# A change to a kernel

A Trainium2 kernel in raw Bass. Each change is traced through the code before it is run; then its result is given, and at the end why.

## The inputs

From the reference program:

~~~python
D_MODEL = 1024
BATCH = 1
SEQ = 256
DEPTH = 2
MEM_LEN = 256
MIX_WIDTH = D_MODEL
HG_WIDTH = MIX_WIDTH // 2
HG_HEADS = 4
HG_DK = HG_WIDTH // HG_HEADS
HG_DV = HG_WIDTH // HG_HEADS
HG_CHUNK = 64
ATT_WIDTH = MIX_WIDTH - HG_WIDTH
ATT_HEADS = 8
ATT_DH = ATT_WIDTH // ATT_HEADS
DILATED_PATTERNS = ((128, 1), (512, 4), (2048, 16))
ROPE_THETA = 10000.0
X_HEADS = 4
X_DH = D_MODEL // X_HEADS
N_GROUPS = 4
EXPERTS_PER_GROUP = 4
N_EXPERTS = N_GROUPS * EXPERTS_PER_GROUP
TOP_K_IN_GROUP = 2
EXPERT_FF = 512
NORM_EPS = 1e-6
IN_PROJ_WIDTH = 4 * HG_WIDTH + 3 * ATT_WIDTH
IN_SPLITS = (HG_WIDTH, 2 * HG_WIDTH, 3 * HG_WIDTH, 4 * HG_WIDTH,
             4 * HG_WIDTH + ATT_WIDTH, 4 * HG_WIDTH + 2 * ATT_WIDTH)
kernel_name = 'hybrid_hgrn2_dilated_attn_hmoe'
F32 = jnp.float32
_drawn_inputs = setup_inputs
def setup_inputs(seed: int = 0) -> dict:
    key = jax.random.key(seed)
    ks = jax.random.split(key, 24)
    def w(k, shape, fan_in):
        return jax.random.normal(k, shape, F32) * (fan_in ** -0.5)
    def gain(k, shape):
        return 1.0 + 0.02 * jax.random.normal(k, shape, F32)
    return {
        'x': jax.random.normal(ks[0], (BATCH, SEQ, D_MODEL), F32),
        'mem': jax.random.normal(ks[1], (BATCH, MEM_LEN, D_MODEL), F32),
        'positions': (jnp.arange(SEQ, dtype=jnp.int32)[None, :]
                      + jax.random.randint(ks[2], (BATCH, 1), 0, 4096, dtype=jnp.int32)),
        'norm_mix': gain(ks[3], (DEPTH, D_MODEL)),
        'w_in': w(ks[4], (DEPTH, D_MODEL, IN_PROJ_WIDTH), D_MODEL),
        'hg_lower_bounds': 1.0 + 0.1 * jax.random.normal(ks[5], (DEPTH, HG_WIDTH), F32),
        'hg_out_norm': gain(ks[6], (DEPTH, HG_WIDTH)),
        'w_out': w(ks[7], (DEPTH, MIX_WIDTH, D_MODEL), MIX_WIDTH),
        'norm_cross': gain(ks[8], (DEPTH, D_MODEL)),
        'norm_mem': gain(ks[9], (DEPTH, D_MODEL)),
        'wq_x': w(ks[10], (DEPTH, D_MODEL, D_MODEL), D_MODEL),
        'wkv_x': w(ks[11], (DEPTH, D_MODEL, 2 * D_MODEL), D_MODEL),
        'wo_x': w(ks[12], (DEPTH, D_MODEL, D_MODEL), D_MODEL),
        'norm_ffn': gain(ks[13], (DEPTH, D_MODEL)),
        'w_router_group': w(ks[14], (DEPTH, D_MODEL, N_GROUPS), D_MODEL),
        'w_router_expert': w(ks[15], (DEPTH, D_MODEL, N_EXPERTS), D_MODEL),
        'w_gate': w(ks[16], (DEPTH, N_EXPERTS, D_MODEL, EXPERT_FF), D_MODEL),
        'w_up': w(ks[17], (DEPTH, N_EXPERTS, D_MODEL, EXPERT_FF), D_MODEL),
        'w_down': w(ks[18], (DEPTH, N_EXPERTS, EXPERT_FF, D_MODEL), EXPERT_FF),
        'norm_final': gain(ks[19], (D_MODEL,)),
    }
def setup_inputs(seed=0):
    import zlib
    import numpy as np
    out = dict(_drawn_inputs(seed))
    spreads = {}
    factors = {'norm_cross': 4.041, 'norm_mem': 3.051, 'norm_final': 2.844}
    for name, (base, spread) in spreads.items():
        noise = np.random.default_rng([zlib.crc32(name.encode()), seed]).standard_normal(out[name].shape)
        drawn = base * np.exp(spread * noise) if base else spread * noise
        out[name] = __import__('jax').numpy.asarray(drawn.astype(out[name].dtype))
    for name, factor in factors.items():
        out[name] = (out[name] * factor).astype(out[name].dtype)
    return out
~~~

## The kernel

This version passes the check below. Parts that the changes do not touch are left out, as marked.

~~~python
import math
from contextlib import ExitStack
import numpy as np
import concourse.bass as bass
from concourse import mybir
P = 128
ALU = mybir.AluOpType
ACT = mybir.ActivationFunctionType
F32 = mybir.dt.float32
I32 = mybir.dt.int32
BF16 = mybir.dt.bfloat16
AX = mybir.AxisListType.X
D = 1024
C = D // P
T = 256
M = T // P
DEPTH = 2
HG_HEADS = 4
ATT_HEADS = 8
# ... lines 20 to 25 left out
W = 512
# ... lines 27 to 38 left out
TOP, HALF, QUARTER = 7, P // 2, P // 4
# ... lines 40 to 43 left out
def job_list():
# ... lines 45 to 48 left out
    for j, some in enumerate(BETWEEN):
# ... lines 50 to 68 left out
NTH = {n: sum(w == EMPTIER[n] for _, w in JOBS[:i + 1]) for i, (n, _) in enumerate(JOBS)}
# ... lines 70 to 74 left out
    bank_of, before, free, begun = {}, {}, [(i % 8, None) for i in range(1, 9)], set()
# ... lines 76 to 95 left out
def unit_places():
    order = []
    for layer in range(DEPTH):
# ... lines 99 to 105 left out
        order += [(layer, key, more.get(j % n)) for j, key in enumerate(EXPERT_UNITS)]
# ... lines 107 to 121 left out
OUT_BANK = ((4, 7), (5, 6))
# ... lines 123 to 127 left out
def out_order(p):
    return [(n, m) for n in range(2) for m in range(M)] if p + 1 < PAIRS else [(n, m) for m in range(M) for n in range(2)]
def put_off(layer, p):
    return p + 1 < PAIRS and (layer + 1 < DEPTH or p < PAIRS // 2)
def rows_first(layer, p):
    return not put_off(layer, p - 1) if p else layer + 1 < DEPTH
def routed_counts(layer):
    names = [(0, "first0"), (0, "first1"), (0, "half")]
    for p in range(PAIRS):
        names += [(p, "gate"), (p, "up")]
        if p and put_off(layer, p - 1):
            names += [(p - 1, f"out{n}{m}") for n, m in out_order(p - 1)]
        acts = [(p, "act0"), (p, "act1")]
        rows = [(p, "rows0"), (p, "rows1")] if p + 1 < PAIRS else []
        names += (rows + acts if rows_first(layer, p) else acts + rows) + [(p, "weights"), (p, "down0"), (p, "down1")]
        if not put_off(layer, p):
            names += [(p, f"out{n}{m}") for n, m in out_order(p)]
    return {name: i + 1 for i, name in enumerate(names)}
EVACUATIONS = 5
ROUTED = [routed_counts(layer) for layer in range(DEPTH)]
# ... lines 148 to 154 left out
def trunk(nc, x_in, mem_in, pos_in, inv_in, gains_in, og_in, w_mix, w_router, w_experts, nf_in, out):
    ctx = ExitStack()
    with ctx:
        def sb(name, shape, dt=F32):
            return ctx.enter_context(nc.sbuf_tensor(name, shape, dt))
        def sem(name):
            return ctx.enter_context(nc.semaphore(name))
        ring = sb("ring", [P, SLOTS, 4096])
        x = sb("x", [P, M, D])
        xs = sb("xs", [P, M, D])
        hT = sb("hT", [P, C, T])
        keys = sb("keys", [P, 2, C, T])
        memT, KT = keys[:, 0, :, :], keys[:, 1, :, :]
        late = sb("late", [P, 4 * M * W])
        hi = late[:, 0:M * W].rearrange("p (m n) -> p m n", m=M)
        gg = late[:, M * W:2 * M * W].rearrange("p (m n) -> p m n", m=M)
        rot = sb("rot", [P, 4 * W])
        av = late[:, 3 * M * W:].rearrange("p (m n) -> p m n", m=M)
        work = sb("work", [P, 4, HG_HEADS * T])
        S = late[:, 2 * M * W:3 * M * W].rearrange("p (m a t) -> p m a t", m=M, a=HG_HEADS)
        PT = sb("PT", [P, 3, ATT_HEADS, P])
        S01 = PT[:, 2, 0:HG_HEADS, :]
        PT0 = PT[:, 0:2, :, :].rearrange("p a (h m) t -> p (a h) m t", m=M)
        PT1 = PT[:, 2, :, :]
        Vx = sb("Vx", [P, M, D])
        lev = sb("lev", [P, 8, P])
        bias0 = sb("bias0", [P, P])
        bias10 = sb("bias10", [P, P])
        ident = sb("ident", [P, P])
        columns = sb("columns", [P, P], BF16)
        gains = sb("gains", [P, DEPTH, 40])
        og = sb("og", [P, W])
# ... lines 187 to 193 stand in the diff
        ones = sb("ones", [P, P], BF16)
        chosen = sb("chosen", [P, M, N_EXPERTS], BF16)
        Q = work[:, 0, :].rearrange("p (a t) -> p a t", a=HG_HEADS)
        K = work[:, 1, :].rearrange("p (a t) -> p a t", a=HG_HEADS)
        F = work[:, 2, :].rearrange("p (a t) -> p a t", a=HG_HEADS)
        TOT = work[:, 3, :].rearrange("p (a t) -> p a t", a=HG_HEADS)
        E = work[:, :, :].rearrange("p a b -> p (a b)")
        attT = xs[:, :, :].rearrange("p a (g t) -> p (a g) t", t=T)
        QxT = rot[:, :].rearrange("p (n t) -> p n t", t=T)
        Px = work[:, 0:2, :].rearrange("p m (h s) -> p m h s", s=T)
        PTx = PT[:, 0:2, :, :].rearrange("p a (h m) t -> p a h m t", m=M)
        ss = sm[:, 0:2]
        rstd = sm[:, 2:4]
        hss = sm[:, 4:12].rearrange("p (m h) -> p m h", m=M)
        hrs = sm[:, 12:20].rearrange("p (m h) -> p m h", m=M)
        nmx = sm[:, 20:36]
        den = sm[:, 36:52]
        xmx = sm[:, 52:60].rearrange("p (m h) -> p m h", m=M)
        xden = sm[:, 60:68].rearrange("p (m h) -> p m h", m=M)
        xrd = sm[:, 68:76].rearrange("p (m h) -> p m h", m=M)
        expo = sm[:, 76:84]
        mss = sm[:, 84:86]
        mrs = sm[:, 86:88]
        msq = sm[:, 88:96]
        posf = sm[:, 96:98]
        ss2 = sm[:, 98:102]
        sq = rot[:, 0:D]
        banks = [ctx.enter_context(nc.psum_tensor(f"bank{i}", [P, W], F32)) for i in range(8)]
        loaded = [[sem(f"loaded{s}_{half}") for half in range(2)] for s in range(SLOTS + 3)]
        last_loaded = [[sem(f"last_loaded{s}_{c}") for c in range(4)] for s in range(2, 6)]
# ... lines 224 to 250 left out
        rot_done = sem("rot_done")
        gate_exp = sem("gate_exp")
        memg_done = sem("memg_done")
        max_done = sem("max_done")
        e_done = sem("e_done")
        shares_done = sem("shares_done")
        hsq_done = sem("hsq_done")
        hms_done = sem("hms_done")
        hrs_done = sem("hrs_done")
        y_done = sem("y_done")
        xmax_done = sem("xmax_done")
        px_scaled = sem("px_scaled")
        lexp_done = sem("lexp_done")
        lmax_done = sem("lmax_done")
        chosen_done = sem("chosen_done")
        flag_done = sem("flag_done")
        slots_read = sem("slots_read")
        x_done = sem("x_done")
        def per_layer(name):
            return [sem(f"{name}{l}") for l in range(DEPTH)]
        d_jobs = per_layer("d_jobs")
        d_gexp = per_layer("d_gexp")
        d_act = per_layer("d_act")
        d_actT = per_layer("d_actT")
        d_added = per_layer("d_added")
        d_chain = per_layer("d_chain")
        r_jobs = per_layer("r_jobs")
        r_hot = per_layer("r_hot")
        r_first = per_layer("r_first")
        r_rowsT = per_layer("r_rowsT")
        r_gexp = per_layer("r_gexp")
# ... lines 282 to 287 stand in the diff
        r_sent = per_layer("r_sent")
        r_loaded = [[sem(f"r_loaded{l}_{q}") for q in range(2)] for l in range(DEPTH)]
        dve_chain, pool_chain, act_chain = sem("dve_chain"), sem("pool_chain"), sem("act_chain")
        fin_done, out_done = sem("fin_done"), sem("out_done")
        def bank(name):
            return banks[BANK[name]]
        def wait_job(eng, L, name):
            eng.wait_ge(job_done, L * NJ + NAMES.index(name) + 1)
        def wait_emptied(eng, L, name):
            who = EMPTIER[name]
            eng.wait_ge(empt[who], L * EMPTIED[who] + NTH[name])
        def slot_view(slot):
            if slot < SLOTS:
                return ring[:, slot, :]
            return {LATE: late[:, :], KEYS: keys[:, :, :, :].rearrange("p a c t -> p (a c t)"), WORK: E}[slot]
        def unit(name, L=0):
            return slot_view(PLACES[L, name][0]).rearrange("p (c n) -> p c n", c=C)
        def wait_loaded(eng, L, key, half):
            slot, nth, _ = PLACES[L, key]
            eng.wait_ge(loaded[slot][half], 16 * nth)
        def wait_free(eng, L, key, half=1):
            slot, _, had = PLACES[L, key]
            if had is None or slot >= SLOTS and had[0] != L:
                if slot >= SLOTS:
                    wait_job(eng, L, {LATE: "ap1", KEYS: "sx11", WORK: "pt11"}[slot])
                return
            l, old = had
            if isinstance(old, tuple):
                first = (3 * PAIRS + 1) * l + 1
                eng.wait_ge(slots_read, first + (0 if half == 0 and old in ((0, 0), (0, 1)) else 3 * old[0] + old[1] // 2 + 1))
# ... lines 318 to 329 left out
        kv_unit = late[:, 0:C * W].rearrange("p (c n) -> p c n", c=C)
# ... lines 331 to 350 left out
        actT = rot[:, 0:W].rearrange("p (c t) -> p c t", c=4)
        HALF_PI = float(np.pi / 2)
        ngmx = wsm[:, 40:42]
        gsum = wsm[:, 42:44]
        gmax = wsm[:, 182:184]
        lexp = wsm[:, 44:52].rearrange("p (m n) -> p m n", m=M)
        e2 = wsm[:, 52:54]
        pad8 = wsm[:, 56:72].rearrange("p (m n) -> p m n", m=M)
        top8 = wsm[:, 72:88].rearrange("p (m n) -> p m n", m=M)
        idx8 = wsm[:, 88:104].rearrange("p (m n) -> p m n", m=M)
        oneg = wsm[:, 104:112].rearrange("p (m n) -> p m n", m=M)
        elog = wsm[:, 112:144].rearrange("p (m n) -> p m n", m=M)
        idxf = wsm[:, 144:160].rearrange("p (m n) -> p m n", m=M)
        io16 = wsm[:, 160:176]
        minus_rstd = wsm[:, 54:56]
        slotf = wsm[:, 216:220].rearrange("p (m k) -> p m k", m=M)
        sloti = wsm[:, 220:224].bitcast(I32)
        base16 = wsm[:, 224:240]
        mostf = wsm[:, 240:241]
        most = wsm[:, 241:242].bitcast(I32)
        top16 = wsm[:, 242:258]
        one2 = PT[:, 1, 0, 0:64].rearrange("p (m k n) -> p m k n", m=M, k=2)
        pick = PT[:, 1, 0, 64:128].rearrange("p (m k n) -> p m k n", m=M, k=2)
        rank = PT[:, 1, 1, 0:32].rearrange("p (m n) -> p m n", m=M)
        by_slot = nc.dram_tensor("by_slot", (N_EXPERTS * CAP, D), F32, kind="Internal").ap()
        rowsT = [hT[:, :, 0:P], hT[:, :, P:T]]
        def rows_T_of(p):
            return rowsT[p % 2] if p else PT[:, 2, :, :]
        rows = [rot[:, 0:D], rot[:, D:2 * D]]
        ract_of = [spare[:, 0, 0:W] for spare in spare_of]
        rexp_of = [spare[:, 1, 0:W] for spare in spare_of]
        ractT_of = [spare[:, 0, W:D].rearrange("p (c t) -> p c t", c=4) for spare in spare_of]
        yrows = PT[:, 2, :, :].rearrange("p h t -> p (h t)")
# ... lines 384 to 389 stand in the diff
        sc2 = wsm[:, 180:182]
        one1 = wsm[:, 184:216].rearrange("p (m n) -> p m n", m=M)
        def either_way(eng, L, routed, dense, routed_first=None, routed_last=None, dense_first=None, dense_last=None):
            eng.wait_ge(flag_done, L + 1)
            fullest = eng.value_load(most[0:1, 0:1], min_val=0, max_val=T)
            with eng.If(fullest > CAP):
                if dense_first:
                    dense_first()
                for p in range(PAIRS):
                    dense(p)
                if dense_last:
                    dense_last()
            with eng.Else():
                if routed_first:
                    routed_first()
                for p in range(PAIRS):
                    routed(p)
                if routed_last:
                    routed_last()
        block = ctx.enter_context(nc.Block())
        @block.sync
        def _(sp):
            for m in range(M):
                sp.dma_start(E[:, m * D:(m + 1) * D], mem_in[m * P:(m + 1) * P, :]).then_inc(mem_loaded[m], 16)
            def load_half(slot, src, half):
                n = C * W // 2
                sp.dma_start(slot_view(slot)[:, half * n:(half + 1) * n], src[:, half * n:(half + 1) * n]).then_inc(loaded[slot][half], 16)
            def load(slot, src):
                for half in range(2):
                    load_half(slot, src, half)
            for L in range(DEPTH):
                for u, name in enumerate(UNITS):
# ... lines 422 to 430 left out
                for i, key in enumerate(EXPERT_UNITS):
# ... lines 432 to 439 left out
                    elif last(L) and key[0] >= PAIRS // 2:
# ... lines 441 to 449 left out
                        else:
                            for c in range(4):
                                for each in two:
                                    part = slice(c * D, (c + 1) * D)
                                    sp.dma_start(slot_view(PLACES[L, each][0])[:, part], expert(*each)[:, part]).then_inc(last_loaded[each[1] - 2][c], 16)
# ... lines 455 to 458 left out
        def _(pe):
# ... lines 460 to 470 left out
            def transposes(L, name, src, rows=P):
                b = open_bank(L, name)
                for k, s in enumerate(src):
# ... lines 474 to 515 left out
            for m in range(M):
                pe.wait_ge(mem_scaled, m + 1)
                for c2 in range(2):
                    b = banks[4 + 2 * m + c2]
                    for k, s in enumerate(by_columns(memrow, m, c2)):
# ... lines 521 to 523 left out
            def layers_from(L, sums_read=None):
# ... lines 525 to 549 left out
                def seventh(name):
                    rows_at, sums_at, weights, weights_at = {
# ... lines 552 to 564 left out
                    for c in range(4):
                        last = nc.tensor.matmul(b[:, :], rows_at[:, c, :], weights[:, c, :], start=(c == 0), stop=(c == 3))
# ... lines 567 to 569 left out
                for j, some in enumerate(BETWEEN):
# ... lines 571 to 578 left out
                    if j == TOP:
# ... lines 580 to 582 left out
                        for a in range(HG_HEADS):
                            for m, b in enumerate(tops):
# ... lines 585 to 605 left out
                for w, name in enumerate(("qT", "kT")):
                    for m in range(M):
                        pe.wait_ge(rot_done, 4 * L + 2 * w + m + 1)
                        rr = rot[:, (2 * w + m) * W:(2 * w + m + 1) * W]
# ... lines 610 to 628 left out
                def two_scores(k):
# ... lines 630 to 632 left out
                    for i, h in enumerate(even):
                        g = h // 2
                        for u, b in enumerate(held_banks):
# ... lines 636 to 692 left out
                for i, (n, m) in enumerate(outputs):
# ... lines 694 to 700 left out
                def q_seventh(name):
                    rows_at, sums_at, weights, weights_at = {
# ... lines 703 to 714 left out
                    for n in range(4):
                        for c in range(4):
                            last = nc.tensor.matmul(b[:, n * P:(n + 1) * P], weights[:, c, n * P:(n + 1) * P], rows_at[:, c, :],
# ... lines 718 to 757 left out
                def p_seventh(name, chunks=range(4)):
                    rows_at, sums_at, weights, weights_at = {
# ... lines 760 to 772 left out
                    for c in chunks:
                        last = nc.tensor.matmul(b[:, :], rows_at[:, c, :], weights[:, c, :], start=(name not in ONTO and c == 0),
# ... lines 775 to 782 left out
                def logits(m):
# ... lines 784 to 786 left out
                    for c in range(C):
                        if c % 4 == 0:
                            wait_emptied(pe, L, f"t5_{m}{c // 4}")
                        for i in range(2):
                            part = slice(HALF * i, HALF * (i + 1))
                            last = nc.tensor.matmul(b[part, 0:NR], hT[:, c, m * P + HALF * i:m * P + HALF * (i + 1)], router[:, c, :],
# ... lines 793 to 852 left out
                def routed_job(last):
                    last.then_inc(r_jobs[L], 1)
                def gate_up(p):
                    for g in range(2):
                        for c in range(C):
                            if g == 0 and c % 4 == 0:
                                pe.wait_ge(r_rowsT[L], 2 * p + 1 + c // 4)
                            for b2 in range(2):
                                if c % 2 == 0:
                                    fill(p, 2 * g + b2, (c // 2,))
                                w = expert_unit(p, 2 * g + b2)[:, c * W:(c + 1) * W]
                                last = nc.tensor.matmul(banks[2 + g][b2 * CAP:(b2 + 1) * CAP, :], rows_T_of(p)[:, c, b2 * CAP:(b2 + 1) * CAP],
                                                        w, start=(c == 0), stop=(c == C - 1))
                            if p == 0 and g == 0 and c == C // 2 - 1:
                                routed_job(last)
                        routed_job(last)
                pe.wait_ge(flag_done, L + 1)
                fullest = pe.value_load(most[0:1, 0:1], min_val=0, max_val=T)
                pe.wait_ge(r_hot[L], 1)
                pe.wait_ge(normed, 6 * L + 6)
                for c2 in range(2):
                    routed_job(gather(1, c2))
                if L + 1 < DEPTH:
                    pe.wait_ge(kv_emptied, 8 + ROUTER_KV)
                gate_up(0)
                def rows_transposes(p, c2):
                    if c2 == 0:
                        pe.wait_ge(r_loaded[L][p % 2], 16 * ((p + 1) // 2))
                        if L + 1 < DEPTH:
                            pe.wait_ge(kv_emptied, 8 + min(p - 2 + ROUTER_KV, LOOP_KV - 1) + 1 if p > 1 else 8 + ROUTER_KV)
                    for k in range(4):
# ... lines 884 to 889 stand in the diff
                                                    start=True, stop=True))
                def turned(p):
                    def next_rows():
                        if p + 1 < PAIRS:
                            rows_transposes(p + 1, 0)
                            rows_transposes(p + 1, 1)
                    if rows_first(L, p):
                        next_rows()
                    if p:
                        pe.wait_ge(r_added[L], 4 * p + 1)
                    for half in range(2):
                        pe.wait_ge(r_act[L], 2 * p + 1 + half)
                        for k in range(2):
                            at = (2 * half + k) * P
                            last = nc.tensor.transpose(banks[ACT_BANK[half]][:, k * P:(k + 1) * P], ract_of[L][:, at:at + P], ident[:, :])
                        routed_job(last)
                    if not rows_first(L, p):
                        next_rows()
                    pe.wait_ge(r_hot[L], p + 2)
                    if p:
                        pe.wait_ge(r_added[L], 4 * p + 4)
                    for m in range(M):
                        last = nc.tensor.transpose(banks[7][:, m * P:(m + 1) * P], gated[:, m, :], ident[:, :])
                    routed_job(last)
                def down(p):
                    by_chunk = L + 1 == DEPTH and p + 1 == PAIRS
                    for n, c in [(n, c) for c in range(4) for n in range(2)] if by_chunk else [(n, c) for n in range(2) for c in range(4)]:
                        if n == 0 and c % 2 == 0:
                            pe.wait_ge(r_evac[L], EVACUATIONS * p + 1 + c // 2)
                        for b2 in range(2):
                            if n == 0:
                                fill(p, 4 + b2, (c,))
                            w = expert_unit(p, 4 + b2)[:, c * D + n * W:c * D + (n + 1) * W]
                            last = nc.tensor.matmul(banks[5 + n][b2 * CAP:(b2 + 1) * CAP, :], ractT_of[L][:, c, b2 * CAP:(b2 + 1) * CAP],
                                                    w, start=(c == 0), stop=(c == 3))
                        if c == 3:
                            routed_job(last)
                def routed(p):
                    if p:
                        gate_up(p)
                    if p and put_off(L, p - 1):
# ... lines 931 to 936 left out
                    if not put_off(L, p):
                        to_tokens(p)
                def dense(p):
                    n4 = 4 * p + 4
                    for b2 in range(2):
# ... lines 942 to 951 left out
                        for m in range(M):
# ... lines 953 to 961 left out
                            for n in range(2):
                                pe.wait_ge(d_added[L], 2 * n4 + 4 * b2 + 2 * m)
                                for c in range(4):
                                    last = nc.tensor.matmul(banks[5 + n][:, :], actT[:, c, :], w[:, c, n * W:(n + 1) * W],
# ... lines 966 to 984 left out
        def _(act):
# ... lines 986 to 990 left out
            for m in range(M):
                act.wait_ge(mem_loaded[m], 16)
                nc.scalar.activation(sq, E[:, m * D:(m + 1) * D], ACT.Square, accum_out=mss[:, m:m + 1]).then_inc(mem_sq, 1)
                act.wait_ge(mem_sq, m + 1)
            for m in range(M):
                for c2 in range(2):
                    act.wait_ge(mem_gained, 2 * m + c2 + 1)
                    nc.scalar.activation(memT[:, 4 * c2:4 * c2 + 4, m * P:(m + 1) * P],
                                         banks[4 + 2 * m + c2][:, :].rearrange("p (c t) -> p c t", c=4), ACT.Copy).then_inc(mem_kept, 1)
# ... lines 1000 to 1010 left out
            def squares(count, ready=None):
                for m in range(M):
                    if ready:
                        wait_emptied(act, L, ready[m])
                    nc.scalar.activation(sq, x[:, m, :], ACT.Square, accum_out=ss[:, m:m + 1]).then_inc(sq_done, 1)
                    act.wait_ge(sq_done, count + m + 1)
            def squares_of_sums(l):
                for m in range(M):
                    for n in range(2):
                        act.wait_ge(x_done, 4 * l + 2 * m + n + 1)
                        k = 2 * m + n
                        last = nc.scalar.activation(rot[:, k * W:(k + 1) * W], x[:, m, n * W:(n + 1) * W], ACT.Square, accum_out=ss2[:, k:k + 1])
                    last.then_inc(sq_done, 1)
                act.wait_ge(sq_done, 6 * (l + 1) + M)
            for L in range(DEPTH):
# ... lines 1026 to 1028 left out
                def empty(name, dst, func=ACT.Copy, scale=1.0, view=None):
                    wait_job(act, L, name)
                    src = bank(name)[:, :] if view is None else view
                    nc.scalar.activation(dst, src, func, scale=scale).then_inc(empt["A"], 1)
                def halves(name):
                    return bank(name)[:, :].rearrange("p (a t) -> p a t", a=2)
                def empty_kv(l, j, b):
# ... lines 1036 to 1038 left out
                    else:
                        dst, src = Vx[:, j % 2, ((j - 4) // 2) * W:((j - 4) // 2 + 1) * W], b[:, :]
                    nc.scalar.activation(dst, src, ACT.Copy).then_inc(kv_emptied, 1)
                def load_kv(u):
                    act.dma_start(late[:, 0:C * W], w_mix[L + 1, u, :, :]).then_inc(kv_loaded, 16)
# ... lines 1044 to 1060 left out
                nc.scalar.activation(hi[:, 1, :], bank("m1")[:, :], ACT.Copy)
                empty("m1", hi[:, 0, :])
                for m in range(M):
                    wait_job(act, L, f"hg{m}")
                    nc.scalar.activation(gg[:, m, :], bank(f"hg{m}")[:, :], ACT.Exp, scale=-1.0).then_inc(gate_exp, 1)
                for w, name in enumerate(("qT", "kT")):
                    for m in range(M):
                        empty(f"{name}{m}", attT[:, 4 * w:4 * w + 4, m * P:(m + 1) * P], scale=(DH ** -0.5 if w == 0 else 1.0),
                              view=bank(f"{name}{m}")[:, :].rearrange("p (g t) -> p g t", t=P))
                for m in range(M):
                    wait_job(act, L, f"hp{m}")
                    nc.scalar.activation(rot[:, m * W:(m + 1) * W], bank(f"hp{m}")[:, :], ACT.Square).then_inc(hsq_done, 1)
# ... lines 1073 to 1076 left out
                for k, (m, heads) in enumerate(SCORES):
                    act.wait_ge(max_done, 6 * L + k + 1)
                    n = (m + 1) * P
                    for h in heads:
                        e = E[:, m * D + h * n:m * D + (h + 1) * n]
                        last = nc.scalar.activation(e, e, ACT.Exp, bias=nmx[:, at:at + 1], accum_out=den[:, at:at + 1])
# ... lines 1083 to 1096 left out
                for k, (g, m) in enumerate(SX_ORDER):
# ... lines 1098 to 1100 left out
                    for i in range(2):
                        h = 2 * g + i
                        last = nc.scalar.activation(Px[:, m, h, :], bank(f"sx{g}{m}")[:, i * T:(i + 1) * T], ACT.Exp,
                                                    bias=xmx[:, m, h:h + 1], scale=X_DH ** -0.5, accum_out=xden[:, m, h:h + 1])
# ... lines 1105 to 1107 left out
                squares(6 * L + 4, ("p_4", "p_3"))
                act.wait_ge(lmax_done, 2 * L + 1)
                for m in range(M):
                    last = nc.scalar.activation(lexp[:, m, :], pad8[:, m, 0:N_GROUPS], ACT.Exp, bias=ngmx[:, m:m + 1],
                                                scale=rstd[:, m:m + 1], accum_out=gsum[:, m:m + 1])
                last.then_inc(lexp_done, 1)
                act.wait_ge(lmax_done, 2 * L + 2)
                for m in range(M):
                    last = nc.scalar.activation(e2[:, m:m + 1], e2[:, m:m + 1], ACT.Exp, scale=rstd[:, m:m + 1])
                last.then_inc(lexp_done, 1)
                if L + 1 < DEPTH:
                    for i in range(ROUTER_KV):
                        next_kv(i, banks[BANK[f"router_kv{i}"]])
                def load_rows(p):
                    act.dma_start(rows[p % 2], by_slot[p * P:(p + 1) * P, :]).then_inc(r_loaded[L][p % 2], 16)
                def units_read(p, name):
                    act.wait_ge(r_jobs[L], ROUTED[L][p, name])
                    act.sem_inc(slots_read, 1)
                def routed(p):
                    if p == 0:
                        act.wait_ge(r_sent[L], 16 * 2 * M)
                        load_rows(1)
                        units_read(p, "half")
                    units_read(p, "gate")
                    nc.scalar.activation(rexp_of[L], banks[2][:, :], ACT.Exp, scale=-1.0).then_inc(r_gexp[L], 1)
                    if p == 0:
                        load_rows(2)
                    units_read(p, "up")
                    for half in range(2):
                        act.wait_ge(r_jobs[L], ROUTED[L][p, f"act{half}"])
# ... lines 1138 to 1150 stand in the diff
                    n4 = 4 * p + 4
                    for b2 in range(2):
                        for m in range(M):
                            act.wait_ge(d_jobs[L], DENSE_JOBS * p + 10 * b2 + m + 1)
                            act.wait_ge(d_act[L], n4 + 2 * b2)
                            nc.scalar.activation(gexp_of[L][:, m, :], banks[m][:, :], ACT.Exp, scale=minus_rstd[:, m:m + 1]).then_inc(d_gexp[L], 1)
                        for m in range(M):
                            act.wait_ge(d_jobs[L], DENSE_JOBS * p + 10 * b2 + 4 + 3 * m + 1)
                            nc.scalar.activation(actT[:, :, :], banks[4][:, :].rearrange("p (c t) -> p c t", c=4), ACT.Copy)\
                              .then_inc(d_actT[L], 1)
                def dense_last():
                    if L + 1 < DEPTH:
                        for j in range(ROUTER_KV, LOOP_KV):
                            next_kv(j, banks[j])
                either_way(act, L, routed, dense, None, None, None, dense_last)
            squares_of_sums(DEPTH - 1)
            for m in range(M):
                for n in range(2):
                    act.wait_ge(fin_done, 2 * m + n + 1)
                    act.dma_start(out[m * P:(m + 1) * P, n * W:(n + 1) * W], xs[:, m, n * W:(n + 1) * W]).then_inc(out_done, 16)
            act.wait_ge(out_done, 16 * 2 * M)
        @block.gpsimd
        def _(pool):
            chain = Chain(pool, pool_chain)
            link = chain.link
            nc.gpsimd.memset(sm[:, :], 0.0).then_inc(zeroed, 1)
            pool.wait_ge(zeroed, 1)
            nc.gpsimd.iota(PT[:, 0, 0, :].bitcast(I32), pattern=[[1, P]], base=P, channel_multiplier=-1)
            nc.gpsimd.iota(PT[:, 1, 0, :].bitcast(I32), pattern=[[1, P]], base=0, channel_multiplier=0)
            nc.gpsimd.iota(PT[:, 1, 1, :].bitcast(I32), pattern=[[0, P]], base=0, channel_multiplier=1).then_inc(iota_done, 1)
# ... lines 1181 to 1186 left out
            nc.gpsimd.affine_select(out=ident[:, :], in_=ident[:, :], compare_op=ALU.not_equal, fill=1.0, base=0,
# ... lines 1188 to 1203 left out
            for L in range(DEPTH):
# ... lines 1205 to 1223 left out
                weight_sums(minus(t1, b12, b11, ALU.subtract))
                pool.wait_ge(weight_sum, 7 * L + 1)
                weight_sums(minus(t2, b22, t1, ALU.subtract))
                pool.wait_ge(weight_sum, 7 * L + 2)
                weight_sums(minus(b12, b22, b12, ALU.subtract))
# ... lines 1229 to 1236 left out
                for j in range(7):
# ... lines 1238 to 1246 left out
                    if 1 <= j <= 4:
                        wait_job(pool, L, "m1")
                        weight_sums(minus(b11[:, j - 1, :], b21[:, j - 1, :], t2[:, j - 1, :], ALU.subtract))
# ... lines 1250 to 1268 left out
        def _(dve):
# ... lines 1270 to 1292 left out
            V.tensor_tensor(ex[0], lb[0], mx, ALU.subtract)
            V.tensor_tensor(ex[1], lb[1], mx, ALU.subtract).then_inc(lb_max, 1)
# ... lines 1295 to 1307 left out
            for table, shift in ((red, 0.25), (ang, 0.0)):
                link(V.tensor_scalar(turns, ang, 1.0 / two_pi, shift, ALU.mult, ALU.add))
                link(V.tensor_scalar(turns, turns, MAGIC, None, ALU.add))
                link(V.tensor_scalar(turns, turns, MAGIC, None, ALU.subtract))
# ... lines 1312 to 1320 left out
            dif, fi, pi = (PT[:, 0, 0, :].bitcast(I32), PT[:, 1, 0, :].bitcast(I32), PT[:, 1, 1, :].bitcast(I32))
            tmp = PT[:, 2, 0, :].bitcast(I32)
            ge, le, m4, m16 = (PT[:, 2, k, :] for k in range(1, 5))
# ... lines 1324 to 1334 left out
            lnc, far = PT[:, 2, 5, :], PT[:, 2, 0, :]
            link(V.tensor_scalar(lnc, m4, LN2, None, ALU.mult))
            link(V.scalar_tensor_tensor(lnc, m16, LN1_5, lnc, ALU.mult, ALU.add))
            link(V.tensor_scalar(bias0[:, :], le, 1.0, -NEG, ALU.subtract, ALU.mult))
            link(V.tensor_tensor(bias0[:, :], bias0[:, :], lnc, ALU.add))
            link(V.tensor_scalar(bias10[:, :], m4, 1.0, -NEG, ALU.subtract, ALU.mult))
            link(V.scalar_tensor_tensor(bias10[:, :], m16, LN2, bias10[:, :], ALU.mult, ALU.add))
            link(V.tensor_tensor(far, lnc, bias10[:, :], ALU.subtract))
# ... lines 1343 to 1356 left out
            V.tensor_tensor(lb[0], ex[0], ex[0], ALU.subtract)
            link(V.tensor_tensor(lb[1], lb[1], ex[0], ALU.subtract))
# ... lines 1359 to 1366 left out
            for L in range(DEPTH):
# ... lines 1368 to 1380 left out
                for i, (one, two, op) in enumerate(((rows_block(1, 0), rows_block(1, 1), ALU.add), (token_sums(0), rows_block(0, 0), ALU.subtract),
                                                    (rows_block(0, 0), rows_block(1, 0), ALU.subtract), (rows_block(0, 1), token_sums(1), ALU.subtract))):
# ... lines 1383 to 1398 left out
                def rotate(w, m):
# ... lines 1400 to 1402 left out
                    r = rot[:, (2 * w + m) * W:(2 * w + m + 1) * W].rearrange("p (h u i) -> p h u i", u=2, i=32)
                    b = PT[:, 0, 0:4, :].rearrange("p a (h u i) -> p (a h) u i", u=2, i=32)
# ... lines 1405 to 1409 left out
                    V.tensor_tensor(r[:, :, 0, :], r[:, :, 0, :], b[:, :, 1, :], ALU.subtract)
# ... lines 1411 to 1421 left out
                for j, some in enumerate(BETWEEN):
# ... lines 1423 to 1438 left out
                    for m in range(M):
# ... lines 1440 to 1443 left out
                        elif j:
                            h = 1 << (j - 1)
                            for i in range(2):
                                rows, cols = slice(HALF * i, HALF * (i + 1)), slice(HALF * i, HALF * (i + 1))
# ... lines 1448 to 1467 left out
                for m in range(M):
                    dve.wait_ge(hsq_done, 2 * L + m + 1)
                    V.tensor_reduce(hss[:, m, :], rot[:, m * W:(m + 1) * W].rearrange("p (h v) -> p h v", v=P), AX, ALU.add).then_inc(hms_done, 1)
# ... lines 1471 to 1514 left out
                def q_weights(i, dst, one, two):
                    V.tensor_tensor(dst, one, two, ALU.subtract).then_inc(q_weight_sum, 1)
                    dve.wait_ge(q_weight_sum, 4 * L + i)
                def p_weights(i, dst, one, two):
                    V.tensor_tensor(dst, one, two, ALU.subtract).then_inc(p_weight_sum, 1)
# ... lines 1520 to 1526 left out
                def add_out(n, m):
                    wait_job(dve, L, f"wo{n}{m}")
                    xv = x[:, m, n * W:(n + 1) * W]
# ... lines 1530 to 1549 left out
                q_tokens(2, token_sums(1), token_sums(0), rows_block(0, 0), ALU.subtract)
                q_tokens(3, token_sums(2), rows_block(0, 0), rows_block(1, 0), ALU.subtract)
                q_tokens(4, token_sums(3), rows_block(0, 1), token_sums(1), ALU.subtract)
# ... lines 1553 to 1599 left out
                p_tokens(1, token_sums(2), rows_block(1, 0), rows_block(0, 0), ALU.subtract)
                def p_sum(name, *parts):
                    wait_job(dve, L, name)
                    for m, n in parts:
                        xv = x[:, m, n * W:(n + 1) * W]
# ... lines 1605 to 1611 left out
                p_tokens(3, token_sums(1), token_sums(0), rows_block(1, 0), ALU.subtract)
                p_tokens(4, token_sums(3), rows_block(1, 1), token_sums(1), ALU.subtract)
# ... lines 1614 to 1619 left out
                def choose(m):
# ... lines 1621 to 1627 left out
                    link(V.tensor_scalar(oneg[:, m, :], io16[:, 0:N_GROUPS], idxf[:, m, 0:1], NEG, ALU.not_equal, ALU.mult))
# ... lines 1629 to 1661 left out
                V.tensor_tensor(e2.unsqueeze(2), top8[:, :, 1:2], top8[:, :, 0:1], ALU.subtract).then_inc(lmax_done, 1)
# ... lines 1663 to 1665 left out
                emptied(V.tensor_tensor(rank[:, 1, :], top16, bk[:, 0:N_EXPERTS], ALU.subtract))
# ... lines 1667 to 1677 left out
                def rows_transposed(p, c2, job):
                    dve.wait_ge(r_jobs[L], job)
                    V.tensor_tensor(rows_T_of(p)[:, 4 * c2:4 * c2 + 4, :], banks[c2][:, :].rearrange("p (c t) -> p c t", c=4),
                                    gains[:, L, 24 + 4 * c2:28 + 4 * c2].unsqueeze(2).to_broadcast([P, 4, P]), ALU.mult).then_inc(r_rowsT[L], 1)
                for c2 in range(2):
                    rows_transposed(0, c2, ROUTED[L][0, f"first{c2}"])
                def taken(semaphore, value):
                    dve.wait_ge(semaphore, value)
                    dve.sem_inc(slots_read, 1)
                def add_pair(p):
                    for n, m in out_order(p):
                        dve.wait_ge(r_jobs[L], ROUTED[L][p, f"out{n}{m}"])
                        xv = x[:, m, n * W:(n + 1) * W]
                        V.tensor_tensor(xv, banks[OUT_BANK[n][m]][:, :], xv, ALU.add).then_inc(r_added[L], 1)
                        if p + 1 == PAIRS:
                            dve.wait_ge(r_added[L], 4 * PAIRS + 1 + 2 * m + n)
                            dve.sem_inc(x_done, 1)
                def routed(p):
                    inner = Chain(dve, r_chain[L], ROUTED_LINKS * p)
                    if p:
                        dve.wait_ge(r_jobs[L], ROUTED[L][p - 1, "weights"])
                    for m in range(M):
                        V.tensor_scalar(hot1[:, m, :], columns[:, :], slotf[:, m, 0:1], w1[:, m:m + 1], ALU.is_equal, ALU.mult)
                        last = V.tensor_scalar(gated[:, m, :], columns[:, :], slotf[:, m, 1:2], w2[:, m:m + 1], ALU.is_equal, ALU.mult)
                    inner.link(last)
                    V.tensor_scalar(slotf[:, :, :], slotf[:, :, :], float(P), None, ALU.subtract)
                    V.tensor_tensor(gated[:, :, :], gated[:, :, :], hot1[:, :, :], ALU.add).then_inc(r_hot[L], 1)
                    dve.wait_ge(r_hot[L], p + 2)
                    dve.wait_ge(r_gexp[L], p + 1)
                    inner.link(V.tensor_scalar(rexp_of[L], rexp_of[L], 1.0, None, ALU.add))
                    inner.link(V.reciprocal(rexp_of[L], rexp_of[L]))
                    inner.link(V.tensor_tensor(rexp_of[L], banks[2][:, :], rexp_of[L], ALU.mult))
                    dve.wait_ge(r_jobs[L], ROUTED[L][p, "up"])
                    for half in range(2):
                        part = slice(half * W // 2, (half + 1) * W // 2)
                        V.tensor_tensor(ract_of[L][:, part], banks[3][:, part], rexp_of[L][:, part], ALU.mult).then_inc(r_act[L], 1)
                    if p and put_off(L, p - 1):
                        add_pair(p - 1)
# ... lines 1716 to 1722 stand in the diff
                    start = Chain(dve, d_chain[L])
                    for m in range(M):
                        V.tensor_scalar(gates[:, m, :], one2[:, m, 0, :], w1[:, m:m + 1], None, ALU.mult)
                        last = V.tensor_scalar(one1[:, m, :], one2[:, m, 1, :], w2[:, m:m + 1], None, ALU.mult)
                    start.link(last)
                    start.link(V.tensor_tensor(gates[:, :, :], gates[:, :, :], one1[:, :, :], ALU.add))
                def dense(p):
                    inner = Chain(dve, d_chain[L], DENSE_LINKS * p + 2)
                    jobs = DENSE_JOBS * p
                    for b2 in range(2):
                        for m in range(M):
                            dve.wait_ge(d_gexp[L], 4 * p + 2 * b2 + m + 1)
                            g = gexp_of[L][:, m, :]
                            inner.link(V.tensor_scalar(g, g, 1.0, None, ALU.add))
                            inner.link(V.reciprocal(g, g))
                            inner.link(V.scalar_tensor_tensor(g, banks[m][:, :], rstd[:, m:m + 1], g, ALU.mult, ALU.mult))
                            dve.wait_ge(d_jobs[L], jobs + 10 * b2 + 2 + m + 1)
                            V.scalar_tensor_tensor(actb_of[L][:, m, :], banks[2 + m][:, :], rstd[:, m:m + 1], g, ALU.mult, ALU.mult).then_inc(d_act[L], 1)
                        if b2:
                            for done in ((12,) if p == 0 else ()) + (12, 14):
                                taken(d_jobs[L], jobs + done)
                        for m in range(M):
                            for n in range(2):
                                dve.wait_ge(d_jobs[L], jobs + 10 * b2 + 4 + 3 * m + 1 + n + 1)
                                xv = x[:, m, n * W:(n + 1) * W]
                                gate = gates[:, m, 2 * p + b2:2 * p + b2 + 1]
                                V.scalar_tensor_tensor(xv, banks[5 + n][:, :], gate, xv, ALU.mult, ALU.add).then_inc(d_added[L], 1)
                    taken(d_jobs[L], jobs + 20)
                    assert inner.n == DENSE_LINKS
                def all_added():
# ... lines 1753 to 1757 left out
            for m in range(M):
                dve.wait_ge(rstd_done, 6 * DEPTH + m + 1)
                for n in range(2):
                    part = slice(n * W, (n + 1) * W)
                    V.scalar_tensor_tensor(xs[:, m, part], x[:, m, part], rstd[:, m:m + 1], final_gain[:, part], ALU.mult, ALU.mult).then_inc(fin_done, 1)
# ... lines 1763 to 1767 left out
def _mix_units(w_in, wkv, w_out, wq, wo):
# ... lines 1769 to 1772 left out
    return np.stack([_chunked(w[:, :, b * W:(b + 1) * W]) for w, b in units], axis=1)
def kernel(**inputs):
# ... lines 1775 to 1787 left out
    experts = [_chunked(a.pop(name)).reshape(DEPTH * N_EXPERTS, P, C * W) for name in ("w_gate", "w_up", "w_down")]
# ... lines 1789 to 1796 left out
~~~

## The check

Each version is built for the chip and then run in the instruction-level simulator with its race detector on. The run must end, and the outputs must be finite and agree with the reference within bounds. A version can fail by a data race, a semaphore race, a deadlock, NaN or inf, wrong values, a read of memory that it has not written, or a refusal by the build. The simulator fills memory that was never written with NaN and refuses most reads of bytes that still belong to an earlier tile. The race detector takes semaphore waits and drains, with what follows from them, as order. Queue order serves between TensorE's matmuls and transposes, except in the row-tile case below; on another engine it does not order a compute instruction's write after an earlier compute instruction's read, whatever the distance. It also counts as data races, when nothing orders them, two engines on one PSUM bank and 32-partition quadrant, reads included; two matmuls from different row tiles of one tiling mode into one bank and quadrant; and two Pool instructions in which different Q7 cores both read or both write the same 16 partitions, the cores being counted from each operand's start partition. A wait on an engine's compute instruction covers its earlier compute instructions. Most reads of SBUF or PSUM bytes last written under another tensor's name are refused, padding included.

## Change 1, to the kernel above

~~~diff
--- before.py
+++ after.py
@@ -187,7 +187,7 @@
         cosT = sb("cosT", [P, M, 32])
         sinT = sb("sinT", [P, M, 32])
         sm = sb("sm", [P, 112])
-        wsm = sb("wsm", [P, 258])
+        wsm = sb("wsm", [P, 259])
         early = PT[:, 2, 6:8, :].rearrange("p a t -> p (a t)")
         gates = sb("gates", [P, M, N_EXPERTS])
         before = sb("before", [P, P], BF16)
@@ -282,6 +282,7 @@
         r_act = per_layer("r_act")
         r_evac = per_layer("r_evac")
         r_added = per_layer("r_added")
+        r_chosenT, r_rest, r_mid = per_layer("r_chosenT"), per_layer("r_rest"), per_layer("r_mid")
         r_chain = per_layer("r_chain")
         rows_zeroed = sem("rows_zeroed")
         r_slots = per_layer("r_slots")
@@ -384,6 +385,11 @@
         hot = PT[:, 0, 0:2, :]
         gated = PT[:, 0, 2:4, :]
         gatedT = PT[:, 0, 4:6, :]
+        chosenT = PT[:, 0, 0, :].bitcast(BF16).rearrange("p (m t) -> p m t", m=M)
+        gate_of_slot = wsm[:, 258:259]
+        y_parts = [PT[:, 2, 0:4, :], PT[:, 2, 4:8, :], PT[:, 1, 4:8, :]]
+        y_high, y_mid, y_low = (part.rearrange("p h t -> p (h t)").bitcast(BF16) for part in y_parts)
+        y_rest = PT[:, 1, 0:4, :].rearrange("p h t -> p (h t)")
         hot1 = PT[:, 0, 6:8, :]
         w1 = wsm[:, 176:178]
         w2 = wsm[:, 178:180]
@@ -884,6 +890,14 @@
                         last = nc.tensor.transpose(banks[c2][:, k * P:(k + 1) * P], rows[p % 2][:, (4 * c2 + k) * P:(4 * c2 + k + 1) * P], ident[:, :])
                     routed_job(last)
                 def to_tokens(p):
+                    if put_off(L, p):
+                        pe.wait_ge(r_chosenT[L], p + 1)
+                        for n, m in out_order(p):
+                            pe.wait_ge(r_rest[L], 4 * p + 2 * n + 2)
+                            for i, part in enumerate((y_high, y_mid, y_low)):
+                                last = nc.tensor.matmul(banks[OUT_BANK[n][m]][:, :], chosenT[:, m, :], part[:, n * W:(n + 1) * W], start=(i == 0), stop=(i == 2))
+                            routed_job(last)
+                        return
                     for n, m in out_order(p):
                         pe.wait_ge(r_evac[L], EVACUATIONS * p + 4 + n)
                         routed_job(nc.tensor.matmul(banks[OUT_BANK[n][m]][:, :], gatedT[:, m, :], yrows[:, n * W:(n + 1) * W],
@@ -1138,13 +1152,25 @@
                         nc.scalar.activation(ractT_of[L][:, 2 * half:2 * half + 2, :], banks[ACT_BANK[half]][:, 0:2 * P].rearrange("p (c t) -> p c t", c=2),
                                              ACT.Copy).then_inc(r_evac[L], 1)
                     act.wait_ge(r_jobs[L], ROUTED[L][p, "weights"])
-                    nc.scalar.activation(gatedT, banks[7][:, 0:M * P].rearrange("p (m t) -> p m t", m=M), ACT.Copy).then_inc(r_evac[L], 1)
+                    weights = banks[7][:, 0:M * P].rearrange("p (m t) -> p m t", m=M)
+                    if put_off(L, p):
+                        nc.scalar.activation(gatedT, weights, ACT.Copy, accum_out=gate_of_slot).then_inc(r_evac[L], 1)
+                    else:
+                        nc.scalar.activation(gatedT, weights, ACT.Copy).then_inc(r_evac[L], 1)
                     if p + 3 < PAIRS:
                         load_rows(p + 3)
                     for n in range(2):
                         act.wait_ge(r_jobs[L], ROUTED[L][p, f"down{n}"])
-                        nc.scalar.activation(yrows[:, n * W:(n + 1) * W], banks[5 + n][:, :], ACT.Copy).then_inc(r_evac[L], 1)
+                        if put_off(L, p):
+                            act.wait_ge(r_evac[L], EVACUATIONS * p + 3)
+                            nc.scalar.activation(y_high[:, n * W:(n + 1) * W], banks[5 + n][:, :], ACT.Copy, scale=gate_of_slot).then_inc(r_evac[L], 1)
+                        else:
+                            nc.scalar.activation(yrows[:, n * W:(n + 1) * W], banks[5 + n][:, :], ACT.Copy).then_inc(r_evac[L], 1)
                     act.sem_inc(slots_read, 1)
+                    if put_off(L, p):
+                        for n in range(2):
+                            act.wait_ge(r_rest[L], 4 * p + 2 * n + 1)
+                            nc.scalar.activation(y_mid[:, n * W:(n + 1) * W], y_rest, ACT.Copy).then_inc(r_mid[L], 1)
                     if L + 1 < DEPTH and ROUTER_KV + p < LOOP_KV:
                         next_kv(ROUTER_KV + p, banks[0])
                 def dense(p):
@@ -1716,7 +1742,18 @@
                     if p + 1 < PAIRS:
                         for c2 in range(2):
                             rows_transposed(p + 1, c2, ROUTED[L][p, f"rows{c2}"])
-                    if not put_off(L, p):
+                    if put_off(L, p):
+                        dve.wait_ge(r_jobs[L], ROUTED[L][p, "weights"])
+                        V.tensor_scalar(chosenT[:, :, :], banks[7][:, 0:M * P].rearrange("p (m t) -> p m t", m=M), 0.0, None, ALU.not_equal)\
+                         .then_inc(r_chosenT[L], 1)
+                        for n in range(2):
+                            part = slice(n * W, (n + 1) * W)
+                            dve.wait_ge(r_evac[L], EVACUATIONS * p + 4 + n)
+                            V.scalar_tensor_tensor(y_rest, banks[5 + n][:, :], gate_of_slot, y_high[:, part], ALU.mult, ALU.subtract).then_inc(r_rest[L], 1)
+                            dve.wait_ge(r_mid[L], 2 * p + n + 1)
+                            V.tensor_tensor(y_low[:, part], y_rest, y_mid[:, part], ALU.subtract).then_inc(r_rest[L], 1)
+                            dve.wait_ge(r_rest[L], 4 * p + 2 * n + 2)
+                    else:
                         add_pair(p)
                     assert inner.n == ROUTED_LINKS
                 def gates_of_all():
~~~

### Trace

1. The diff in order.
- `wsm` grows from 258 to 259 fp32 columns.
- New semaphores per layer: `r_chosenT`, `r_rest`, `r_mid` (six in all).
- New views: `chosenT` on `PT[:, 0, 0, :]` as bf16; `gate_of_slot` on `wsm` column 258; `y_high` on `PT[:, 2, 0:4]`, `y_mid` on `PT[:, 2, 4:8]`, `y_low` on `PT[:, 1, 4:8]`, `y_rest` on `PT[:, 1, 0:4]`.
- PE `to_tokens`: for put-off pairs, three bf16 matmuls per output into `OUT_BANK` (4, 7, 5, 6).
- ACT `routed`: accumulator output on the bank 7 evacuation, scaled copies of banks 5 and 6 into `y_high`, and two copies `y_rest` to `y_mid`.
- DVE `routed`: `chosenT` from bank 7, then `y_rest` and `y_low`, reading banks 5 and 6.

2. Shapes. `PT[:, 0, 0, :]` is 128 fp32 = 256 bf16, so (m=2, t=128) fits. Each y part is 4 * 128 fp32 = 1024 bf16 = D. `y_rest` is 512 fp32 = W, the size of one half. `chosenT[:, m, :]` is [128 slots, 128 tokens], and the part slice is [128, 512]: one 2 KiB bank of output. Both operands are bf16. The added wsm column is 4 bytes; the six semaphores join a total whose declarations are partly left out.

3. Arithmetic. Is the accumulator the slot's gate? `gated[token, m, slot]` is nonzero only where a token occupies the slot, so a row of the transposed bank holds that one weight and zeros; the sum over 256 is the weight. `chosenT` is 1.0 where it is nonzero. y*gate splits into high, mid and low bf16 parts, each residue formed in fp32, so the sum of three matmuls keeps about fp32 precision. Values look sound. The flags `start=(i == 0), stop=(i == 2)` form one group per bank, with no interleaved group.

4. Counts of `r_evac`. For p=0: act0 1, act1 2, weights 3, down0 4, down1 5. ACT waits `EVACUATIONS * p + 3` = 3 before reading `gate_of_slot` as scale; DVE waits 4 and 5. At p=3 the values are 18, 19, 20. Either branch still increments five times, so `EVACUATIONS` = 5 holds.

5. Counts of `r_rest` and `r_mid`. p=0: DVE y_rest n=0 makes r_rest 1, ACT waits 1 and makes r_mid 1, DVE waits 1 and writes y_low, r_rest 2. For n=1 the values are 3, 2, 4. At p=3: 13, r_mid 7, 14, then 15, 8, 16. Layer 0 runs p=0..6 through this branch and ends at 28 and 14; layer 1 runs p=0..3. Put-off pairs are a prefix of each layer, so no count is skipped. Could it deadlock? ACT issues both y_high copies before waiting on r_rest, and DVE needs only those, so no cycle arises there.

6. Reuse of `y_rest`. For n=1 DVE overwrites it after ACT read it (r_mid waited) and after its own y_low read (`dve.wait_ge(r_rest[L], 4 * p + 2 * n + 2)`). This closes across pairs too.

7. Reuse of y parts against PE. PE reads pair p's parts in the put-off `to_tokens(p)`. The PE call site is left out, but `routed_counts` puts out jobs of p-1 before weights and down of p. DVE runs `add_pair(p - 1)` before its new writes; ACT writes `y_high` only after `down0` of p. DVE's y_high read at p-1 is covered by ACT's earlier r_rest wait 4(p-1)+3. In layer 0 at p=7, `yrows` covers y_high and y_mid: the down jobs follow PE's wait on r_rest 28, covering the last y_mid read.

8. Overlays. `y_high` and `y_mid` lie on `rows_T_of(0)`; gate_up(0) has been read when down0 is counted. `chosenT` lies on `hot`: PE's visible use of `hot`-era data is the gather, and it precedes the weights job on PE. `one2` and `pick` under y_rest belong to the choosing phase or to the dense branch. All are parts of the tensor `PT`.

9. Banks 5 and 6. ACT reads bank 5+n for y_high; DVE reads it after `dve.wait_ge(r_evac[L], EVACUATIONS * p + 4 + n)`, so these two reads are ordered. While DVE reads bank 5, ACT may read bank 6: different banks. PE writes 5 and 6 in n=1 outputs after r_rest 4p+4. Closed.

10. Bank 7. ACT: `act.wait_ge(r_jobs[L], ROUTED[L][p, "weights"])`, then an activation reading `banks[7][:, 0:M * P]` into `gatedT`. DVE: `dve.wait_ge(r_jobs[L], ROUTED[L][p, "weights"])`, then `V.tensor_scalar(chosenT[:, :, :], banks[7][:, 0:M * P]...)`. Does something order these two reads? Their start condition is the same PE increment. At p=0, the ACT read raises r_evac to 3, and DVE's first r_evac wait (4) stands after its chosenT instruction. The DVE read raises r_chosenT to 1, which only PE awaits. ACT's first wait on DVE after this is `r_rest`, after its bank 7 read.

11. Could earlier waits order them indirectly? DVE before chosenT awaits the rows jobs, which PE issues before the weights job; ACT's read comes after the weights job. So no PE event before that job can carry completion of ACT's read. In the opposite direction, ACT waits on nothing from DVE between the job and its read. Neither read precedes the other.

12. Is a pair of reads a fault? The Trainium skill's PSUM page says two different engines on one bank and quadrant collide, ScalarE read against VectorE read included, and can return wrong data; the check counts it as well. Both accesses cover 128 partitions and the same 256 columns, so all four quadrants meet. It happens at L=0, p=0 already and at each put-off pair.

13. Other spots. PE's n=0 output into bank 7 waits r_chosenT and r_rest 2, which imply both bank 7 reads are finished. The scaled copy takes a [P, 1] fp32 SBUF operand, which ScalarE accepts. scalar_tensor_tensor has one PSUM tensor and one SBUF tensor, within VectorE's limit of one PSUM input.

14. Weighing: counts, values and SBUF reuse hold in the printed lines. The unordered ACT and DVE reads of bank 7 have no ordering on any schedule, and are met in the first routed pair of layer 0. The forecast is a data race through a PSUM bank conflict; the semaphore total is a small residual risk.

Verdict before the run: it fails with a data race (chance of passing: 4 in 100).

### Result

The version failed with a data race.

~~~text
PsumBankConflict: PSUM bank conflict (core 0): Activation READ(bank7) and the earlier DVE READ(bank7) both use PSUM bank 7, partitions 0-31, and nothing orders them: the earlier instruction is DVE instruction #336 and engine Activation is only synchronized with DVE instructions through #333.
Prior Instruction I-11944 : DVE TensorScalarPtr wait:S[r_jobs0]>=10 out=[dt.bfloat16@PT_set:[[6144, 128], [1, 256]]] in=[dt.float32@bank7_set:[[512, 128], [1, 256]], 0] op0=AluOpType.not_equal reverse0=False op1=AluOpType.bypass reverse1=False apply_transpose=False is_tensor_scalar_addr=False is_scalar_tensor_tensor=False is_tensor_tensor_scan=False negate_second_output=False  update:S[r_chosenT0]++1
Current Instruction I-9818 : ACT Activation wait:S[r_jobs0]>=10 out=[dt.float32@PT_set+512:[[3072, 128], [1, 256]], dt.float32@wsm_set+258:[[259, 128], [1, 1]]] in=[dt.float32@bank7_set:[[512, 128], [1, 256]], 0, 1, 0] func=ActivationFunctionType.Copy  update:S[r_evac0]++1
~~~

## Trying a fix

Steps 10 to 12 found this fault: ACT's I-9818 and DVE's I-11944 both read `bank7` on `r_jobs0` >= 10 alone, and ACT knows DVE only through #333, not #336. A repair can put one read behind the other; ACT's own `r_evac` increment already allows that.

~~~diff
--- before.py
+++ after.py
@@ -1744,5 +1744,5 @@
                             rows_transposed(p + 1, c2, ROUTED[L][p, f"rows{c2}"])
                     if put_off(L, p):
-                        dve.wait_ge(r_jobs[L], ROUTED[L][p, "weights"])
+                        dve.wait_ge(r_evac[L], EVACUATIONS * p + 3)
                         V.tensor_scalar(chosenT[:, :, :], banks[7][:, 0:M * P].rearrange("p (m t) -> p m t", m=M), 0.0, None, ALU.not_equal)\
                          .then_inc(r_chosenT[L], 1)
~~~

The third `r_evac` increment of a pair comes from ACT's bank 7 read, which itself waited for the weights job, so DVE now follows both that read and PE's write. ACT needs nothing from `chosenT` to get there, so no cycle appears, and no count changes. PE's next write to bank 7 still waits for `r_chosenT`. The residual risk is a fault behind the first one, in left-out uses of the `PT` regions or in the bf16 split. Chance of passing: 83 in 100.

The patched version passed the check.

The run confirms the cause and the single changed wait; the patched version was not run on a chip. The patch cures the fault: DVE still reads bank 7, but only once ACT's read has completed. It gives up nothing but the overlap of those two reads, which was the fault itself, and keeps the whole change.

## Why change 1 failed

The check's statement decides it: two engines on one PSUM bank and quadrant race when nothing orders them, reads included. Before the change ACT alone read the transposed weights in bank 7, and PE's outputs there followed its `r_evac` increments. A chip would be harmed if the reads overlap: by the Trainium skill's PSUM page they raise `PSUM_COLLISION` and mostly return wrong data. This kernel's overlap on a chip is not run.

The trace in hindsight. Steps 10 to 12 decided it.

Two sentences say more than the printed lines do. Step 5's "DVE needs only those" leaves out DVE's waits on `r_mid`; ACT raises each count of it after an `r_rest` increment that DVE makes before that wait, so there is still no cycle. Step 8 says "`chosenT` lies on `hot`: PE's visible use of `hot`-era data is the gather". `chosenT` and `hot` start at `PT[:, 0, 0, :]`, but the printed code never shows what `gather` reads, so that use is not visible.

Recounted and right: `r_rest` ends at 28 and `r_mid` at 14 in layer 0; at p=3 `r_evac` gives 18, 19, 20.

Step 7 rested on a left-out call site, and step 8 partly on left-out lines. The patched version keeps the six semaphores and the `y_rest`, `y_mid` and `y_low` overlays, and it passed, which settles those doubts for the check.

To carry over. When a change gives a second engine its own access to a PSUM bank and quadrant that another engine uses, look for what orders the two accesses, directly or through other engines, because accesses of two engines to one bank and quadrant collide when they overlap, two reads included.
